# A change to a kernel

A Trainium2 kernel in raw Bass. Each change is traced through the code before it is run; then its result is given, and at the end why.

## The inputs

From the reference program:

~~~python
D_MODEL = 1024
BATCH = 1
SEQ = 512
DEPTH = 2
DEC_BATCH = 8
DEC_SEQ = 1
PAST_LEN = 4096
PAGE_SIZE = 128
N_MIXERS = 2
N_ML = (DEPTH + 1) // 2
N_GD = DEPTH // 2
N_MEM = 256
D_FF = 2816
FFN_RES = 0.5
EPS = 1e-6
ML_HEADS = 4
ML_DV = D_MODEL // ML_HEADS
ML_DQK = ML_DV // 2
ML_CHUNK = 64
ML_PROJ = 2 * ML_HEADS * ML_DQK + 2 * D_MODEL + 2 * ML_HEADS
GD_HEADS = 8
GD_DK = 128
GD_DV = D_MODEL // GD_HEADS
GD_CONV = 4
GD_CHUNK = 64
GD_QKV = 2 * GD_HEADS * GD_DK + GD_HEADS * GD_DV
GD_PROJ = GD_QKV + GD_HEADS * GD_DV + 2 * GD_HEADS
XA_HEADS = 4
XA_DH = D_MODEL // XA_HEADS
kernel_name = 'hybrid_mlstm_gdn_macaron_memory_step'
~~~

The reference program's inputs, by name, type and shape:

~~~text
x_prompt: float32 [1, 512, 1024]
x_sample: float32 [8, 1, 1024]
mem_prompt: float32 [1, 256, 1024]
cache_mem_k: float32 [2, 8, 256, 4, 256]
cache_mem_v: float32 [2, 8, 256, 4, 256]
state_mlstm_C: float32 [1, 8, 4, 128, 256]
state_mlstm_n: float32 [1, 8, 4, 128]
state_mlstm_m: float32 [1, 8, 4]
state_gdn_S: float32 [1, 8, 8, 128, 128]
state_gdn_conv: float32 [1, 8, 3, 3072]
g_ffn1: float32 [2, 1024]
ffn1_w_gate: float32 [2, 1024, 2816]
ffn1_w_up: float32 [2, 1024, 2816]
ffn1_w_down: float32 [2, 2816, 1024]
g_mix: float32 [2, 1024]
ml_w_in: float32 [1, 1024, 3080]
ml_b_i: float32 [1, 4]
ml_b_f: float32 [1, 4]
ml_g_head: float32 [1, 1024]
ml_w_out: float32 [1, 1024, 1024]
gd_w_in: float32 [1, 1024, 4112]
gd_conv_w: float32 [1, 4, 3072]
gd_a_log: float32 [1, 8]
gd_dt_bias: float32 [1, 8]
gd_g_out: float32 [1, 128]
gd_w_out: float32 [1, 1024, 1024]
g_xattn: float32 [2, 1024]
g_mem: float32 [2, 1024]
xa_w_q: float32 [2, 1024, 1024]
xa_w_k: float32 [2, 1024, 1024]
xa_w_v: float32 [2, 1024, 1024]
xa_w_o: float32 [2, 1024, 1024]
g_ffn2: float32 [2, 1024]
ffn2_w_gate: float32 [2, 1024, 2816]
ffn2_w_up: float32 [2, 1024, 2816]
ffn2_w_down: float32 [2, 2816, 1024]
g_final: float32 [1024]
~~~

## The kernel

This version passes the check below. Parts that the changes do not touch are left out, as marked.

~~~python
from contextlib import ExitStack, contextmanager
import concourse.bass as bass
from concourse import mybir
ALU = mybir.AluOpType
ACT = mybir.ActivationFunctionType
AX = mybir.AxisListType
F32 = mybir.dt.float32
F32R = mybir.dt.float32r
BF16 = mybir.dt.bfloat16
P = 128
D = 1024
KC = D // P
LP = 512
NS = 8
T = LP + NS
TH = T // 2
FF = 2816
FC = FF // P
FH = FC // 2
NTG = 5
TG = T // NTG
NMEM = 256
MT = NMEM // P
XH = 4
# ... lines 25 to 27 left out
GH = 8
EPS = 1e-6
TB = LP // P
# ... lines 31 to 33 left out
        self.eng, self.sem, self.base, self.k, self.i, self.per = eng, sem, 0, 0, None, 0
    def link(self, ins):
        self.k += 1
        ins.then_inc(self.sem, 1)
        n = self.base + self.k
        self.eng.wait_ge(self.sem, n if self.i is None else self.i * self.per + n)
    @contextmanager
    def loop(self, count, per):
        self.base, self.k, self.per = self.base + self.k, 0, per
# ... lines 43 to 46 left out
        self.base, self.k, self.i = self.base + count * per, 0, None
class Steps:
    def __init__(self, sem, names):
        self.sem, self.n, self.at = sem, len(names), {x: k + 1 for k, x in enumerate(names)}
        assert len(self.at) == self.n
        self.told = 0
    def done(self, ins, *name, r=0):
        assert self.told % self.n + 1 == self.at[name], (name, self.told)
        self.told += 1
        ins.then_inc(self.sem, 1)
    def wait(self, eng, *name, r=0):
        eng.wait_ge(self.sem, r * self.n + self.at[name])
def halves(ap):
    return ap.rearrange("p (a b) -> p a b", a=2)
def program(nc, a, o):
    with ExitStack() as ctx:
        def sb(name, shape, dt=F32):
            return ctx.enter_context(nc.sbuf_tensor(name, shape, dt))
        def sem(name):
            return ctx.enter_context(nc.semaphore(name))
        x = sb("x", [P, KC, T])
        base_xg = nc.sbuf_base
        xg_hi = sb("xg_hi", [P, KC, T], F32R)
        xg_lo = sb("xg_lo", [P, KC, T], F32R)
        fg = nc.alloc_sbuf_tensor_at("fg", [P, KC, T], F32, offset=base_xg)
        base_raw = nc.sbuf_base
        raw = sb("raw", [P, 4, FH * P])
        w_hi = sb("w_hi", [P, 2, FH * P], F32R)
        w_lo = sb("w_lo", [P, 2, FH * P], F32R)
        base_R = nc.sbuf_base
        R = sb("R", [P, T])
        ssq = sb("ssq", [P, T])
        base_sq = nc.sbuf_base
        sq = sb("sq", [P, 2, T])
        base_tmp = nc.sbuf_base
        tmp = sb("tmp", [P, 3, T + 4])
# ... lines 83 to 85 left out
        ident = sb("ident", [P, P])
# ... lines 87 to 91 left out
        cols = sb("cols", [P, 97])
        convw = sb("convw", [P, 96])
        msq = sb("msq", [TG, NTG])
        rtok = sb("rtok", [TG, NTG])
# ... lines 96 to 99 left out
        base = nc.sbuf_base
# ... lines 101 to 114 left out
        AT_HID, AT_T = 12288, room - 2 * 4 * 4 * TH * 4
        assert AT_HID + FC * T * 4 <= AT_T
        wS = nc.alloc_sbuf_tensor_at("wS", [P, 4, 4, P], F32, offset=base)
        wq7 = nc.alloc_sbuf_tensor_at("wq7", [P, 2, 4, P], F32R, offset=base + 8192)
        hid = nc.alloc_sbuf_tensor_at("hid", [P, FC, T], F32, offset=base + AT_HID)
        hid_lo = nc.alloc_sbuf_tensor_at("hid_lo", [P, FC, T], F32R, offset=base + AT_HID)
        Bf = nc.alloc_sbuf_tensor_at("Bf", [P, KC, T], F32, offset=base + AT_HID + 4 * T * 4)
# ... lines 122 to 127 stand in the diff
        def hid_high():
            at_t = lambda t, k: base + AT_T + t * 4 * TH * 4 + (k // 2) * 4 * 4 * TH * 4 + (k % 2) * T * 4
            at = ([base + T * 4 * k for k in range(3)] + [at_t(0, k) for k in range(4)] + [at_t(3, k) for k in range(4)]
                  + [base_keep + 400 * 4, base + 6240, base + 6240 + T * 4]
                  + [at_t(1, k) for k in range(4)] + [at_t(2, k) for k in range(4)])
            return [nc.alloc_sbuf_tensor_at(f"hid_hi{n}", [P, T], F32R, offset=p) for n, p in enumerate(at)]
        hid_hi = hid_high()
        ACC = ctx.enter_context(nc.psum_tensor("ACC", [P, 4, 512], F32))
        M = ctx.enter_context(nc.psum_tensor("M", [P, 4, 512], F32))
        w_in = [sem(f"w_in{s}") for s in range(4)]
        w_hi_done = sem("w_hi_done")
        w_split = sem("w_split")
        mm_done = sem("mm_done")
        acc_free = sem("acc_free")
# ... lines 142 to 152 left out
        t_b = sem("t_b")
# ... lines 154 to 157 left out
        xg_hi_done = sem("xg_hi_done")
        xg_ready = sem("xg_ready")
        sq_done = sem("sq_done")
        ssq_added = sem("ssq_added")
        nrm_tok = sem("nrm_tok")
        nrm_ms = sem("nrm_ms")
        nrm_pow = sem("nrm_pow")
        nrm_bc = sem("nrm_bc")
# ... lines 166 to 168 left out
        ins_done = sem("ins_done")
# ... lines 170 to 175 left out
        def gcol(name, c):
            return cols[:, vec_at[name] + c:vec_at[name] + c + 1]
# ... lines 178 to 203 left out
        def ffn(which, l, gain_after):
# ... lines 205 to 214 left out
            dp = phase(f"ffn{which}_{l}_down", "down", 2 * KC, FH, down, gain=gain_after, res=n_res[0], factor=0.5,
                       ff=n_ff[0])
# ... lines 217 to 228 left out
        ML_QK, ML_V, ML_O = [phase(name, "proj", 8, KC, by4(cols_src(a["ml_w_in"][0][:, at * P:(at + 8) * P])),
                                   norm=n_norm[0] if at == 0 else None, n0=at)
# ... lines 231 to 260 left out
        xin_s = put("xin_s", [NS, D])
        vec_in = put("vec_in", [97, P])
        conv_in = put("conv_in", [96, P])
# ... lines 264 to 361 left out
        xs = keep[:, 0:264].rearrange("p (n t) -> p n t", n=24)
# ... lines 363 to 374 left out
        def pe_unit(pe, ph, j, i, extra=None, apart=True):
# ... lines 376 to 381 left out
            first, last = (j % 2 == 0, j % 2 == 1) if ph.per_tile == 2 else (True, True)
# ... lines 383 to 390 left out
            for n, (k, these) in enumerate(order):
                wh = w_hi[:, slot, k * P:(k + 1) * P]
                wl = w_lo[:, slot, k * P:(k + 1) * P]
# ... lines 394 to 407 left out
        def pe_norm_tok(pe, r):
            pe.wait_ge(ssq_added, (KC - 1) * (r + 1))
            for g in range(NTG):
                mm = pe.matmul(M[0:TG, 0, g:g + 1], ssq[:, g * TG:(g + 1) * TG], ones[:, 0:1], start=True, stop=True)
            mm.then_inc(nrm_tok, 1)
# ... lines 413 to 418 left out
        def pe_phase(pe, ph, before={}, mid={}, low={}, second=None):
# ... lines 420 to 456 left out
        def sp_phase(sp, ph, first=True, others=True, after={}):
            def unit(i, j):
                u = ph.u0 + j
                if not (isinstance(i, int) and u + 4 * i < 4):
                    sp.wait_ge(w_split, i * 4 + (u - 3))
                if ph.kind == "down" and isinstance(i, int) and i == 0:
                    Q.sp_room(sp, ph.ff, j)
                sp.dma_start(raw[:, j, 0:ph.kn * P].rearrange("p (k c) -> p k c", c=P), ph.src(i, j)).then_inc(w_in[j], 16)
# ... lines 465 to 477 left out
        def act_split(act, ph, i, j, d):
            u, q = ph.u0 + j + d, ph
            n = q.kn * P
            act.wait_ge(w_in[(j + d) % 4], i * 16 + 16 * (u // 4 + 1))
            if d == 2:
                act.wait_ge(mm_done, i * 4 + (u - 1))
            act.activation(w_hi[:, j % 2, 0:n], raw[:, (j + d) % 4, 0:n], ACT.Copy).then_inc(w_hi_done, 1)
        def dve_split(dve, ph, i, j, d):
            u = ph.u0 + j + d
            n = ph.kn * P
            dve.wait_ge(w_hi_done, i * 4 + (u + 1))
            dve.tensor_tensor(w_lo[:, j % 2, 0:n], raw[:, (j + d) % 4, 0:n], w_hi[:, j % 2, 0:n].bitcast(F32),
                              ALU.subtract).then_inc(w_split, 1)
        def split_next(split, eng, ph, j):
# ... lines 492 to 495 left out
            if split is act_split:
                eng.wait_ge(w_in[j - 2], 16 * (u // 4 + 1))
                eng.wait_ge(mm_done, u - 1)
                eng.activation(w_hi[:, s, 0:n], raw[:, j - 2, 0:n], ACT.Copy).then_inc(w_hi_done, 1)
            else:
                eng.wait_ge(w_hi_done, u + 1)
                eng.tensor_tensor(w_lo[:, s, 0:n], raw[:, j - 2, 0:n], w_hi[:, s, 0:n].bitcast(F32),
                                  ALU.subtract).then_inc(w_split, 1)
        def act_chunk(act, c, res, gain, ready):
            ready()
            to = fg if gain == "g_final" else xg_hi
            act.activation(to[:, c, :], x[:, c, :], ACT.Copy, scale=gcol(gain, c)).then_inc(xg_hi_done, 1)
            if c == 0:
                act.activation(ssq[:], x[:, c, :], ACT.Square).then_inc(sq_done, 1)
            else:
                if c > 2:
                    act.wait_ge(ssq_added, (KC - 1) * res + c - 2)
                elif res > 0:
                    act.wait_ge(ssq_added, (KC - 1) * res)
                act.activation(sq[:, c % 2, :], x[:, c, :], ACT.Square).then_inc(sq_done, 1)
        def dve_chunk(dve, c, res, gain):
            dve.wait_ge(xg_hi_done, KC * res + c + 1)
            dve.scalar_tensor_tensor(xg_lo[:, c, :], x[:, c, :], gcol(gain, c), xg_hi[:, c, :].bitcast(F32),
                                     ALU.mult, ALU.subtract).then_inc(xg_ready, 1)
        def pool_chunks(pool, res):
            for c in range(1, KC):
                pool.wait_ge(sq_done, KC * res + c + 1)
# ... lines 523 to 528 stand in the diff
            dve_mean(dve, r)
            dve_spread(dve, own, r)
        def dve_mean(dve, r):
            dve.wait_ge(nrm_tok, r + 1)
            dve.tensor_scalar(msq[:], M[0:TG, 0, 0:NTG], 1.0 / D, EPS, ALU.mult, ALU.add).then_inc(nrm_ms, 1)
        def dve_spread(dve, own, r):
            dve.wait_ge(nrm_bc, r + 1)
            own.link(dve.tensor_copy(R[:, 0:4 * TG], M[:, 1, 0:4 * TG]))
            own.link(dve.tensor_copy(R[:, 4 * TG:T], M[:, 2, 0:TG]))
        def acc_of(pair):
            return ACC[:, 2 * pair:2 * pair + 2, 0:TH]
        def act_phase(act, ph, after={}, first_write=None, first={}):
            its = ph.units // 4
            assert not after or its == 2
            def step(i, j, last):
# ... lines 544 to 546 left out
                if ph.res is not None and (ph.kind == "out" or j % 2 == 1):
# ... lines 548 to 550 left out
                    act_chunk(act, c, ph.res, ph.gain, lambda: act.wait_ge(acc_free, ph.t0 + c + 1))
# ... lines 552 to 568 left out
        def conv_silu(act, q):
# ... lines 570 to 572 left out
            act.activation(gp[:, CONV[q], 0:LP], sq[:, q % 2, 0:LP], ACT.Silu).then_inc(cv_silu, 1)
            if q < 16:
                if q == 0:
                    act.wait_ge(nrm_tok, GD_K.norm + 1)
                if q >= 2:
                    gd_pe.wait(act, "sq", q - 2)
                act.wait_ge(cv_silu, q + 1)
                gd_act.done(act.activation(sqb(q), gp[:, CONV[q], 0:LP], ACT.Square), "sq", q)
        def dve_phase(dve, own, ph, after={}, first={}):
# ... lines 582 to 612 left out
            def unit_step(i, j, last):
# ... lines 614 to 623 left out
                if ph.res is not None:
# ... lines 625 to 629 left out
                    dve.scalar_tensor_tensor(halves(x[:, c, :]), y, ph.factor, halves(x[:, c, :]),
                                             ALU.mult, ALU.add).then_inc(acc_free, 1)
                    if ph.gain != "g_final":
                        dve_chunk(dve, c, ph.res, ph.gain)
                elif ph.kind == "q":
                    n = 4 * i + j
                    dve.tensor_tensor(halves(tmp[:, 2, 0:T]), acc_of(pair), halves(R[:]), ALU.mult).then_inc(acc_free, 1)
                    dve.wait_ge(acc_free, tau1 + 4 * i)
# ... lines 638 to 644 left out
                elif ph.kind in ("proj", "projz"):
                    to = {"proj": pm, "projz": gp}[ph.kind]
                    n = i * 4 + (ph.n0 + j)
                    dst = to[:, bass.ds(n, 1), :].rearrange("p o (a b) -> p (o a) b", a=2)
                    dve.tensor_tensor(dst, acc_of(pair), halves(R[:]), ALU.mult).then_inc(acc_free, 1)
                elif ph.kind == "memkv":
                    to = kT if ph.n0 == 0 else vT
                    dve.tensor_copy(to[:, 4 * i + j, :], ACC[:, 2 * pair, 0:NMEM]).then_inc(acc_free, 1)
# ... lines 653 to 686 left out
        def dve_loop(own, dve, lo, hi, per):
            own.base, own.k, own.per = own.base + own.k - lo * per, 0, per
# ... lines 689 to 691 left out
                assert own.k == per, (own.k, per)
            own.base, own.k, own.i = own.base + hi * per, 0, None
        def steps(name, names):
# ... lines 695 to 702 stand in the diff
        g_split = sem("g_split")
        g_hi = sem("g_hi")
        g_in = sem("g_in")
# ... lines 706 to 726 left out
        def loads_of_setup():
            f = [(xin_s[:], a["x_sample"][:, 0, :])]
            at = 0
            for name in ("g_ffn1", "g_mix", "g_xattn", "g_mem", "g_ffn2", "g_final", "ml_g_head"):
                n = KC * (1 if name == "g_final" else a[name].shape[0])
                src = a[name].rearrange("(c p) -> c p", p=P) if name == "g_final" else a[name].rearrange("l (c p) -> (l c) p", p=P)
                f.append((vec_in[at:at + n, :], src))
                at += n
            f.append((vec_in[96:97, :], a["gd_g_out"]))
            f.append((conv_in[:], a["gd_conv_w"][0].rearrange("j (c p) -> (j c) p", p=P)))
            for n, v in enumerate(["ml_b_i", "ml_b_f", "gd_a_log", "gd_dt_bias"]):
# ... lines 738 to 749 stand in the diff
                             w[:, c0 + k * n:c0 + (k + 1) * n].rearrange("(k p) c -> p k c", p=P)).then_inc(g_in, 16)
        def x_bank(b):
            return (ACC if b < 2 else M)[:, 2 * (b % 2):2 * (b % 2) + 2, :]
        def pe_setup(pe):
            def block(b):
                pe.wait_ge(x_in[b], 16)
                for c in range(KC):
                    mm = pe.transpose(x_bank(b)[:, c // 4, (c % 4) * P:(c % 4 + 1) * P], xin[:, b, c * P:(c + 1) * P], ident[:])
                su_pe.done(mm, "x", b)
# ... lines 759 to 773 stand in the diff
            return x_bank(b)[:, half, :].rearrange("p (c t) -> p c t", c=4)
        def dve_setup(dve, own):
            def block(b):
                su_pe.wait(dve, "x", b)
                su_dve.done(dve.tensor_copy(x_to(b, 0), x_from(b, 0)), "x", b)
            own.link(dve.memset(tmp[:], 0.0))
# ... lines 780 to 793 stand in the diff
        def act_setup(act):
# ... lines 795 to 810 stand in the diff
        def first_split_dve(dve, u):
            dve.wait_ge(w_hi_done, u + 1)
            dve.tensor_tensor(w_lo[:, u, 0:KC * P], raw[:, u, 0:KC * P], w_hi[:, u, 0:KC * P].bitcast(F32),
                              ALU.subtract).then_inc(w_split, 1)
        def pool_setup(pool, own):
            own.link(pool.memset(masks[:, 2, :], 0.0))
            su_pool.done(pool.affine_select(out=ident[:], in_=masks[:, 2, :], compare_op=ALU.not_equal, fill=1.0, base=0,
# ... lines 818 to 839 left out
        class Quads:
# ... lines 841 to 894 left out
            def sp(self, sp, ph, m0=2, m1=NP):
                f = ph.ff
                for m in range(m0, m1):
                    if m < 4:
                        sp.wait_ge(w_split, ph.u0 + m)
# ... lines 900 to 918 left out
            def product(self, pe, u, name):
# ... lines 920 to 923 left out
                    pe.matmul(out, w[:, 0, k], lo, start=False, stop=False, skip_group_check=True)
                    mm = pe.matmul(out, w[:, 1, k], hi, start=False, stop=k == 3, skip_group_check=True)
# ... lines 926 to 932 stand in the diff
                pe.wait_ge(acc_free, ph.t0 + 4)
                pe.wait_ge(t_ready, 4 * f + 1)
# ... lines 935 to 945 left out
            def pe_pair(self, pe, f, u, i=None):
# ... lines 947 to 967 left out
                snapped(3)
                self.product(pe, u, "7")
# ... lines 970 to 977 stand in the diff
                    for d in range(2):
                        self.pe_pair(pe, f, 4 + d, i)
                for u in (NP - 2, NP - 1):
                    self.pe_pair(pe, f, u)
                pe.wait_ge(q_post, self.post(f, NP - 1, "22"))
                self.product(pe, NP - 1, "4")
            def high(self, act, ph, u, group):
                f = ph.ff
# ... lines 986 to 994 left out
                    act.wait_ge(q_mm, self.made(f, u - 1, "4"))
                elif group != "4" and u >= 3:
# ... lines 997 to 1003 stand in the diff
            def low(self, dve, ph, u, group):
# ... lines 1005 to 1019 stand in the diff
                dve.wait_ge(t_b, KC * f + (4 if t == 0 else KC))
                if t in (1, 3):
                    dve.wait_ge(t_f, 4 * f + t)
                a, b, op = [(b12, b11, ALU.subtract), (b22, Tf[:, 0], ALU.add), (b22, b12, ALU.add),
                            (b21, Tf[:, 1], ALU.subtract)][t]
                dve.tensor_tensor(Tf[:, t], a, b, op).then_inc(t_f, 1)
# ... lines 1026 to 1075 stand in the diff
                self.low(dve, ph, 2, "63")
                self.dve_t_low(dve, f, 3)
            def total(self, dve, f, u, name):
                self.raw_wait(dve, f, u)
                if u > 2:
                    dve.wait_ge(q_split, self.split(f, u - 1, "57" if name == "57" else "63"))
                q = lambda n: self.quarter(u, n)
                if name == "57":
                    dve.tensor_tensor(wS[:, 0:2], q("21").unsqueeze(1).to_broadcast([P, 2, 4, P]), wraw[:, u % 2, 1:3],
                                      ALU.subtract).then_inc(q_sum, 1)
                    return
                dve.wait_ge(q_sum, self.summed(f, u, "57" if name == "6" else "6"))
                a, b = {"6": (q("11"), wS[:, 0]), "3": (q("12"), wS[:, 2])}[name]
                dve.tensor_tensor(wS[:, 2 if name == "6" else 3], a, b, ALU.subtract).then_inc(q_sum, 1)
            def keep_part(self, act, ph, u, n):
# ... lines 1091 to 1093 left out
                if u < 4:
                    act.wait_ge(acc_free, ph.t0 + 4)
                else:
                    act.wait_ge(q_post, self.post(f, u - 2, "22"))
                act.activation(snap[:, u % 2, n - 1], self.bank(u, name), ACT.Copy).then_inc(q_snap, 1)
            def silu(self, act, f, u, t):
# ... lines 1100 to 1103 left out
                act.activation(sq[:, t], sq[:, t], ACT.Silu).then_inc(silu_done, 1)
            def hid_high(self, act, f, n):
# ... lines 1106 to 1114 left out
                act.activation(hid_hi[n][:], hid[:, n], ACT.Copy).then_inc(hid_hi_done, 1)
# ... lines 1116 to 1118 left out
            def down_high(self, act, ph, j):
                dn = ph.next
                act.wait_ge(w_in[j], 16 * (dn.u0 // 4 + 1))
                act.wait_ge(q_mm, self.made(ph.ff, NP - 1, "67"[j]))
                act.activation(w_hi[:, j, 0:FH * P], raw[:, j, 0:FH * P], ACT.Copy).then_inc(w_hi_done, 1)
            def down_low(self, dve, ph, j):
                dn = ph.next
                dve.wait_ge(w_hi_done, dn.u0 + j + 1)
                dve.wait_ge(q_mm, self.made(ph.ff, NP - 1, "34"[j]))
                dve.tensor_tensor(w_lo[:, j, 0:FH * P], raw[:, j, 0:FH * P], w_hi[:, j, 0:FH * P].bitcast(F32),
                                  ALU.subtract).then_inc(w_split, 1)
# ... lines 1130 to 1162 left out
            def c1(self, dve, f, u):
# ... lines 1164 to 1166 left out
                dve.tensor_tensor(halves(self.to(u, 0)), sums, snap[:, u % 2, 0:3:2], ALU.add).then_inc(q_post, 1)
            def c11(self, dve, f, u):
                dve.wait_ge(q_mm, self.made(f, u, "2"))
                dve.wait_ge(q_snap, self.snapped(f, u, 1))
                dve.tensor_tensor(self.to(u, 0)[:, 0:TH], self.bank(u, "2"), snap[:, u % 2, 0], ALU.add).then_inc(q_post, 1)
            def c12(self, dve, f, u):
                dve.wait_ge(q_mm, self.made(f, u, "3"))
                dve.wait_ge(q_snap, self.snapped(f, u, 3))
                dve.tensor_tensor(self.to(u, 0)[:, TH:T], self.bank(u, "3"), snap[:, u % 2, 2], ALU.add).then_inc(q_post, 1)
            def c22(self, dve, f, u):
                dve.wait_ge(q_mm, self.made(f, u, "7"))
                dve.wait_ge(q_snap, self.snapped(f, u, 2))
                dve.tensor_tensor(self.to(u, 1)[:, TH:T], self.bank(u, "7"), snap[:, u % 2, 1], ALU.add).then_inc(q_post, 1)
            def c21(self, dve, f, u):
                dve.wait_ge(q_mm, self.made(f, u, "4"))
                dve.tensor_tensor(self.to(u, 1)[:, 0:TH], self.bank(u, "4"), self.scale(u, 1)[:, 0:TH], ALU.mult).then_inc(q_post, 1)
            def to(self, u, t):
                return hid[:, u - 1 + t] if u % 2 else sq[:, t]
            def scale(self, u, t):
# ... lines 1186 to 1189 left out
            def half2(self, dve, f, u):
                self.scaled_wait(dve, f, u, 1)
                dve.wait_ge(q_post, self.post(f, u, "22"))
                y = self.to(u, 1)[:, TH:T]
                dve.tensor_tensor(y, y, self.scale(u, 1)[:, TH:T], ALU.mult)
            def full1(self, dve, f, u):
                self.scaled_wait(dve, f, u, 0)
# ... lines 1197 to 1205 stand in the diff
                        self.low(dve, ph, u, "63")
                        self.low(dve, ph, u, "57")
                        self.half2(dve, f, u - 1)
                    self.total(dve, f, u + 1, "57")
# ... lines 1210 to 1212 left out
                    self.total(dve, f, u + 1, "6")
# ... lines 1214 to 1242 left out
        Q = Quads()
# ... lines 1244 to 1247 left out
        def pool_cache(pool, l, phs):
            for n in range(2 * NS):
                if n < RING:
                    pool.wait_ge(mm_done, phs[1].u0)
# ... lines 1252 to 1256 left out
                src = a["cache_mem_k" if n < NS else "cache_mem_v"][l, n % NS].rearrange("(m p) h d -> p m (h d)", p=P)
                pool.dma_start(cache[:, s], src).then_inc(c_in[s], 16)
        def cache_wait(eng, l, n):
            eng.wait_ge(c_in[n % RING], 16 * (l * (2 * NS // RING) + n // RING + 1))
        def sp_mem(sp, l, phs):
            if l >= 0:
                sp.wait_ge(mm_done, phs[0].u0)
# ... lines 1264 to 1269 left out
        def act_mem(act, own, l, ready):
            def squares():
                ready()
                act.wait_ge(at_in, 16 * (l + 1))
                for m in range(MT):
                    ins = act.activation(memT[:].rearrange("p c m -> p (c m)")[:, m * D:(m + 1) * D], memN[:, m, :],
                                         ACT.Square, accum_out=macc[:, m:m + 1])
                at_act.done(ins, "msq")
# ... lines 1278 to 1313 left out
        def pe_kv_natural(pe, l, n):
            src = kT if n < 2 else vT
# ... lines 1316 to 1482 left out
        def dve_scores(dve, own, l):
# ... lines 1484 to 1507 left out
            def spaced():
                at_pe.wait(dve, "pT8", r=l)
                own.link(dve.memset(pd[:], 0.0))
                for m in range(MT):
                    src = ACC[:, 3, m * 32:(m + 1) * 32].rearrange("p (b h) -> p h b", h=XH)
# ... lines 1513 to 1582 left out
        class MLstm:
# ... lines 1584 to 1599 left out
            gain = cols[:, vec_at["ml_g_head:0"]:vec_at["ml_g_head:0"] + KC]
# ... lines 1601 to 1609 left out
            def sq(self):
# ... lines 1611 to 1747 left out
            def squares(self, pe, h):
                halved = h < MLH - 1
                if halved:
                    ml_pool.wait(pe, "sa", h)
                else:
                    ml_act.wait(pe, "sq", h)
                for b in range(TB):
                    for e in range(1 if halved else 2):
                        mm = pe.matmul(M[:, 3, 4 + b:5 + b], self.sq()[:, e * TB + b], ones[:, 0:1],
                                       start=e == 0, stop=halved or e == 1)
                ml_pe.done(mm, "nsq", h)
# ... lines 1759 to 1764 left out
            def pe(self, pe):
                self.squares(pe, MLH - 1)
                ml_dve.wait(pe, "cp", MLH - 1)
                for c in range(KC):
                    mm = pe.transpose(M[0:NS, c // 4, (c % 4) * P:(c % 4 + 1) * P], pm[:, 8 + c, LP:T], ident[:])
                ml_pe.done(mm, "v8")
                ml_dve.wait(pe, "n", MLH - 2)
                self.spread(pe, MLH - 1)
                ml_pool.wait(pe, "yl", MLH - 2)
                ml_dve.wait(pe, "y8")
# ... lines 1775 to 1792 left out
            def act_hooks(self, act, own):
# ... lines 1794 to 1844 left out
                def squares(h):
                    ml_pe.wait(act, "num", h)
                    if h > 0:
                        ml_pe.wait(act, "nsq", h - 1)
                    ml_act.done(act.activation(self.sq(), M[:, 0:2, :].rearrange("p e (b t) -> p (e b) t", b=TB), ACT.Square), "sq", h)
# ... lines 1850 to 1865 left out
                first = {2 * h + 1: lambda h=h: squares(h) for h in range(MLH)}
# ... lines 1867 to 1907 left out
            def dve_hooks(self, dve, own):
# ... lines 1909 to 1993 left out
                first = {2 * h: lambda h=h: probs(h) for h in range(MLH)}
# ... lines 1995 to 2024 left out
            def dve(self, dve, own):
                t8 = lambda n: ml_t8[:, n, 0:32].rearrange("p (h b) -> p h b", h=MLH)
                heb = lambda n: ml_t8[:, n, :].rearrange("p (h e b) -> p h e b", h=MLH, e=2)
                cb = lambda n: ml_t8[:, n, :].rearrange("p (c b) -> p c b", b=NS)
                last = MLH - 1
                def gated(h):
                    ml_act.wait(dve, "sig", h)
                    ml_dve.wait(dve, "n", h)
                    z = pm[:, 16 + 2 * h:18 + 2 * h, 0:LP]
                    ml_dve.done(dve.tensor_tensor(z, z, pm[:, 8 + 2 * h:10 + 2 * h, 0:LP], ALU.mult), "y", h)
                self.means(dve, own, last)
                gated(last - 1)
                own.link(dve.tensor_copy(ml_t8[:, 9, :], M[:, 3, 64:128]))
                own.link(dve.tensor_tensor(t8(10), heb(9)[:, :, 0, :], heb(9)[:, :, 1, :], ALU.add))
                ml_dve.done(dve.scalar_tensor_tensor(t8(10), t8(10), 1.0 / 256, t8(5), ALU.mult, ALU.add), "ms8")
                ml_act.wait(dve, "r8")
                own.link(dve.reciprocal(t8(11), t8(11)))
                own.link(dve.tensor_tensor(heb(0), heb(7), t8(11).unsqueeze(2).to_broadcast([P, MLH, 2, NS]), ALU.mult))
                own.link(dve.tensor_tensor(cb(0), cb(0), self.gain.unsqueeze(2).to_broadcast([P, KC, NS]), ALU.mult))
                ml_act.wait(dve, "sig", last)
                own.link(dve.tensor_tensor(cb(0), cb(0), pm[:, 16:24, LP:T], ALU.mult))
                ml_pe.wait(dve, "v8")
                own.link(dve.tensor_copy(ml_y_hi[:, :, LP:T], cb(0)))
                ml_dve.done(dve.tensor_tensor(ml_y_lo[:, :, LP:T], cb(0), ml_y_hi[:, :, LP:T].bitcast(F32), ALU.subtract), "y8")
                self.normed(dve, last)
                gated(last)
                z = pm[:, 16 + 2 * last:18 + 2 * last, 0:LP]
                ml_act.wait(dve, "yh", last)
                c = slice(2 * last, 2 * last + 2)
                ml_dve.done(dve.tensor_tensor(ml_y_lo[:, c, 0:LP], z, ml_y_hi[:, c, 0:LP].bitcast(F32), ALU.subtract), "yl", last)
# ... lines 2055 to 2113 left out
        MLX = MLstm()
# ... lines 2115 to 2170 left out
        class Gdn:
# ... lines 2172 to 2347 left out
            def pe(self, pe):
# ... lines 2349 to 2389 left out
                def xt6(n):
                    def ready(g):
                        gd_act.wait(pe, "Y6", n, g)
                        gd_dve.wait(pe, "XT5", n, g)
# ... lines 2394 to 2396 left out
                def u(c):
                    def ready(g):
                        gd_dve.wait(pe, "XT6", c, g)
                        if c > 0:
                            gd_dve.wait(pe, "r", c, g)
                            gd_dve.wait(pe, "n", c - 1, g)
                    src = uu if c > 0 else vNc
# ... lines 2404 to 2554 left out
            def act(self, act, own):
                def values(n):
# ... lines 2557 to 2562 left out
                    for h in range(GH):
                        if h % 4 == 0:
                            gd_pe.wait(act, "v", n, h // 4)
                        ins = act.activation(vNc[:, h, :], M[:, 2 * (h // 4), (h % 4) * P:(h % 4 + 1) * P], ACT.Copy,
                                             scale=self.lnk[:, n * GH + h:n * GH + h + 1])
# ... lines 2568 to 2791 left out
            def dve(self, dve, own):
                hs = lambda g: slice(4 * g, 4 * g + 4)
                ts = lambda c: slice(c * P, (c + 1) * P)
                gain = cols[:, 96:97]
# ... lines 2796 to 3000 left out
        def act_final(act):
            act.wait_ge(nrm_pow, NRES + 1)
            for b in (1, 3):
                fi_pe.wait(act, "t", b)
                fi_act.done(act.activation(yf[:, b, :].rearrange("p (a c) -> p a c", a=2), fi_bank(b), ACT.Copy,
                                           scale=rfin[:, b:b + 1]), "y", b)
# ... lines 3007 to 3043 left out
        def pe_attention(pe, l, phs):
# ... lines 3045 to 3050 left out
            pe_phase(pe, phs[3], mid={0: lambda: at_dve.wait(pe, "yl", XH - 1, r=l)})
# ... lines 3052 to 3068 left out
        def _(sp):
# ... lines 3070 to 3095 left out
            Q.sp(sp, FF21[0])
# ... lines 3097 to 3099 left out
            GDX.sp_end(sp)
        @block.tensor
# ... lines 3102 to 3110 stand in the diff
            pe_phase(pe, ML_O, mid=g, low=low)
            MLX.pe(pe)
            mid, low = MLX.pe_updates(pe)
# ... lines 3114 to 3122 stand in the diff
            pe_phase(pe, GD_V, mid=v)
            pe_phase(pe, GD_Z, mid=z)
            GDX.pe(pe)
            mid, low = GDX.pe_rows(pe)
# ... lines 3127 to 3135 stand in the diff
            own = Own(act, act_own)
            act_loads(act)
            act_setup(act)
            for ph in FF10:
                if ph.kind == "gateup":
                    Q.act(act, ph, None)
                else:
                    act_phase(act, ph)
            qk, v, g, first = MLX.act_hooks(act, own)
# ... lines 3145 to 3167 left out
            for ph in FF21:
                if ph.kind == "gateup":
                    Q.act(act, ph, phases[phases.index(ph) - 1])
# ... lines 3171 to 3173 left out
        @block.vector
        def _(dve):
            own = Own(dve, dve_own)
# ... lines 3177 to 3183 stand in the diff
            dve_phase(dve, own, ML_QK, after=qk)
            dve_phase(dve, own, ML_V, after=v)
            dve_phase(dve, own, ML_O, after=g, first=first)
# ... lines 3187 to 3205 left out
            for ph in FF21:
                if ph.kind == "gateup":
                    Q.dve(dve, own, ph)
                else:
                    dve_phase(dve, own, ph)
            dve_final(dve, own)
        @block.gpsimd
# ... lines 3213 to 3219 stand in the diff
            pool_mem(pool, 0)
            pool_cache(pool, 0, XA0)
            pool_chunks(pool, 3)
            pool_chunks(pool, 4)
            pool_chunks(pool, 5)
            GDX.pool(pool, own)
            pool_chunks(pool, 6)
# ... lines 3227 to 3258 left out
~~~

## The check

Each version is built for the chip and then run in the instruction-level simulator with its race detector on. The run must end, and the outputs must be finite and agree with the reference within bounds. A version can fail by a data race, a semaphore race, a deadlock, NaN or inf, wrong values, a read of memory that it has not written, or a refusal by the build. The simulator fills memory that was never written with NaN and refuses most reads of bytes that still belong to an earlier tile.

## Change 1, to the kernel above

~~~diff
--- before.py
+++ after.py
@@ -122,6 +122,8 @@
         Tf = nc.alloc_sbuf_tensor_at("Tf", [P, 4, 4, TH], F32, offset=base + AT_HID + 12 * T * 4)
         T_hi = nc.alloc_sbuf_tensor_at("T_hi", [P, 4, 4, TH], F32R, offset=base + AT_T)
         T_lo = nc.alloc_sbuf_tensor_at("T_lo", [P, 4, 4, TH], F32R, offset=base + AT_T + 4 * 4 * TH * 4)
+        w2_hi = nc.alloc_sbuf_tensor_at("w2_hi", [P, KC * P], F32R, offset=base + AT_T + 3 * 4 * TH * 4)
+        w2_lo = nc.alloc_sbuf_tensor_at("w2_lo", [P, KC * P], F32R, offset=base + AT_T + 7 * 4 * TH * 4)
         wraw = nc.alloc_sbuf_tensor_at("wraw", [P, 2, 4, 4, P], F32, offset=base_raw)
         wq = nc.alloc_sbuf_tensor_at("wq", [P, 7, 2, 4, P], F32R, offset=base_raw + 16384)
         snap = nc.alloc_sbuf_tensor_at("snap", [P, 2, 3, TH], F32, offset=base_tmp)
@@ -523,6 +525,8 @@
                 if c > 1:
                     pool.wait_ge(ssq_added, (KC - 1) * res + c - 1)
                 pool.tensor_tensor(ssq[:], ssq[:], sq[:, c % 2, :], ALU.add).then_inc(ssq_added, 1)
+            pool_power(pool, res)
+        def pool_power(pool, res):
             pool.wait_ge(nrm_ms, res + 1)
             pool.tensor_tensor(rtok[:], msq[:], mhalf[0:TG, 0:NTG], ALU.pow).then_inc(nrm_pow, 1)
         def dve_norm(dve, own, r):
@@ -695,8 +699,8 @@
             return Steps(sem(name), [n if isinstance(n, tuple) else (n,) for n in names])
         def zeros40(n):
             return pick[0:40, 0:1].to_broadcast([40, n])
-        su_pe = steps("su_pe", [("x", b) for b in range(TB)] + ["vec"])
-        su_dve = steps("su_dve", [("x", b) for b in range(TB)] + ["vec", "xs"])
+        su_pe = steps("su_pe", [("x", b) for b in range(TB)] + ["vec", "conv"])
+        su_dve = steps("su_dve", [("x", b) for b in range(TB)] + ["xs", "conv"])
         su_act = steps("su_act", [("x", b) for b in range(TB)])
         su_pool = steps("su_pool", ["ident", "gm", "const"])
         x_in = [sem(f"x_in{b}") for b in range(TB)]
@@ -738,12 +742,14 @@
                 f.append((small[0:a[v].shape[1], n:n + 1], a[v].rearrange("o h -> h o")))
             return f
         SETUP = loads_of_setup()
+        NVEC = 9
+        vec_done = sem("vec_done")
         def sp_setup(sp):
             for b in range(TB):
                 sp.dma_start(xin[:, b, :], a["x_prompt"][0, b * P:(b + 1) * P, :]).then_inc(x_in[b], 16)
         def act_loads(act):
-            for dst, src in SETUP:
-                act.dma_start(dst, src).then_inc(ins_done, 16)
+            for n, (dst, src) in enumerate(SETUP):
+                act.dma_start(dst, src).then_inc(vec_done if n < NVEC else ins_done, 16)
         def sp_gate(sp, w, c0, n):
             for k, at in ((0, 0), (1, 32)):
                 sp.dma_start(gm_raw[:, :, at:at + n],
@@ -759,15 +765,17 @@
             su_pool.wait(pe, "ident")
             for b in range(TB):
                 block(b)
-            pe.wait_ge(ins_done, 16 * len(SETUP))
-            su_dve.wait(pe, "x", 2)
-            pe.transpose(M[:, 0, 0:97], vec_in[:], ident[0:97, 0:97])
-            pe.transpose(M[:, 0, 128:224], conv_in[:], ident[0:96, 0:96])
+            pe.wait_ge(vec_done, 16 * NVEC)
+            su_dve.wait(pe, "x", 0)
+            pe.transpose(ACC[:, 0, 0:97], vec_in[:], ident[0:97, 0:97])
             for c in range(KC):
-                mm = pe.transpose(M[:, 0, 256 + c * NS:256 + (c + 1) * NS], xin_s[:, c * P:(c + 1) * P], ident[0:NS, 0:NS])
+                mm = pe.transpose(ACC[:, 0, 256 + c * NS:256 + (c + 1) * NS], xin_s[:, c * P:(c + 1) * P], ident[0:NS, 0:NS])
             su_pe.done(mm, "vec")
-            su_dve.wait(pe, "x", TB - 1)
+            su_dve.wait(pe, "xs")
             su_act.wait(pe, "x", TB - 1)
+        def pe_conv(pe):
+            pe.wait_ge(ins_done, 16 * (len(SETUP) - NVEC))
+            su_pe.done(pe.transpose(M[:, 1, 416:512], conv_in[:], ident[0:96, 0:96]), "conv")
         def x_to(b, half):
             return x[:, 4 * half:4 * half + 4, b * P:(b + 1) * P]
         def x_from(b, half):
@@ -780,14 +788,23 @@
             for b in range(TB):
                 block(b)
             su_pe.wait(dve, "vec")
-            own.link(dve.tensor_copy(cols[:], M[:, 0, 0:97]))
-            su_dve.done(dve.tensor_copy(convw[:], M[:, 0, 128:224]), "vec")
-            su_dve.done(dve.tensor_copy(x[:, :, LP:T], M[:, 0, 256:256 + KC * NS].rearrange("p (c t) -> p c t", t=NS)), "xs")
+            own.link(dve.tensor_copy(cols[:], ACC[:, 0, 0:97]))
+            su_dve.done(dve.tensor_copy(x[:, :, LP:T], ACC[:, 0, 256:256 + KC * NS].rearrange("p (c t) -> p c t", t=NS)), "xs")
+            first_split_dve(dve, 0)
+            def squares(c):
+                dve.wait_ge(sq_done, c + 1)
+                if c > 1:
+                    dve.wait_ge(ssq_added, c - 1)
+                dve.tensor_tensor(ssq[:], ssq[:], sq[:, c % 2, :], ALU.add).then_inc(ssq_added, 1)
             for c in range(KC):
-                if c == 3:
-                    first_split_dve(dve, 0)
                 dve_chunk(dve, c, 0, "g_ffn1:0")
-            first_split_dve(dve, 1)
+                if c == 1:
+                    first_split_dve(dve, 1)
+                if c > 1:
+                    squares(c - 1)
+            su_pe.wait(dve, "conv")
+            su_dve.done(dve.tensor_copy(convw[:], M[:, 1, 416:512]), "conv")
+            squares(KC - 1)
             su_pool.wait(dve, "const")
             dve.tensor_copy(two_r[:], two[:])
             own.link(dve.tensor_copy(ident_r[:], ident[0:40, 0:40]))
@@ -795,16 +812,20 @@
             for b in range(TB):
                 su_pe.wait(act, "x", b)
                 su_act.done(act.activation(x_to(b, 1), x_from(b, 1), ACT.Copy), "x", b)
+            first_split_act(act, 0)
             su_dve.wait(act, "xs")
             su_act.wait(act, "x", TB - 1)
-            for c in range(KC):
-                if c == 3:
-                    first_split_act(act, 0)
-                act.activation(xg_hi[:, c, :], x[:, c, :], ACT.Copy, scale=gcol("g_ffn1:0", c)).then_inc(xg_hi_done, 1)
+            def squares(c):
                 if c > 2:
                     act.wait_ge(ssq_added, c - 2)
                 act.activation(ssq[:] if c == 0 else sq[:, c % 2, :], x[:, c, :], ACT.Square).then_inc(sq_done, 1)
-            first_split_act(act, 1)
+            for c in range(KC):
+                act.activation(xg_hi[:, c, :], x[:, c, :], ACT.Copy, scale=gcol("g_ffn1:0", c)).then_inc(xg_hi_done, 1)
+                if c == 1:
+                    first_split_act(act, 1)
+                if c > 0:
+                    squares(c - 1)
+            squares(KC - 1)
         def first_split_act(act, u):
             act.wait_ge(w_in[u], 16)
             act.activation(w_hi[:, u, 0:KC * P], raw[:, u, 0:KC * P], ACT.Copy).then_inc(w_hi_done, 1)
@@ -926,7 +947,7 @@
                 mm.then_inc(q_mm, 1)
             def pe_first(self, pe, ph):
                 f = ph.ff
-                pe.wait_ge(acc_free, ph.t0 + 3)
+                pe.wait_ge(acc_free, ph.t0 + 1)
                 pe.wait_ge(q_split, self.holds(f, 2, "1"))
                 self.product(pe, 2, "1")
                 self.product(pe, 2, "2")
@@ -970,8 +991,9 @@
                 if last:
                     split("2")
                     self.product(pe, u, "2")
-            def pe(self, pe, ph):
+            def pe(self, pe, ph, first=False):
                 f = ph.ff
+                self.pe_plain(pe, ph, first)
                 self.pe_first(pe, ph)
                 self.pe_pair(pe, f, 3)
                 with pe.Fori(1, NP // 2 - 2) as i:
@@ -997,7 +1019,7 @@
                     act.wait_ge(q_mm, max(self.made(f, u - 1, name) for name in group))
                 elif group == "12":
                     act.wait_ge(w_split, ph.u0 + 4)
-                    act.wait_ge(mm_done, ph.u0 + 3)
+                    act.wait_ge(mm_done, ph.u0 + 1)
                 elif group != "4" or u == 3:
                     act.wait_ge(mm_done, ph.u0 + 4)
                 act.activation(self.part(u, group, 0), self.source(u, group), ACT.Copy).then_inc(q_high, 1)
@@ -1005,15 +1027,24 @@
                 dve.wait_ge(q_high, self.split(ph.ff, u, group))
                 dve.tensor_tensor(self.part(u, group, 1), self.source(u, group), self.part(u, group, 0).bitcast(F32),
                                   ALU.subtract).then_inc(q_split, 1)
-            def act_x(self, act, ph, prev):
-                if prev is None:
+            def third_high(self, act, ph, first):
+                if first:
                     su_pool.wait(act, "const")
+                    su_pe.wait(act, "conv")
                 else:
                     act.wait_ge(mm_done, ph.u0)
+                act.wait_ge(w_in[2], 16 * (ph.u0 // 4 + 1))
+                act.activation(w2_hi[:], raw[:, 2, 0:KC * P], ACT.Copy).then_inc(w_hi_done, 1)
+            def third_low(self, dve, ph):
+                dve.wait_ge(w_hi_done, ph.u0 + 3)
+                dve.tensor_tensor(w2_lo[:], raw[:, 2, 0:KC * P], w2_hi[:].bitcast(F32), ALU.subtract).then_inc(w_split, 1)
+            def act_x(self, act, gain):
                 for c in range(KC):
-                    act.activation(Bf[:, c], x[:, c, :], ACT.Copy, scale=gcol(prev.gain if prev else "g_ffn1:0", c)).then_inc(t_b, 1)
-            def act_t(self, act, f, t):
+                    act.activation(Bf[:, c], x[:, c, :], ACT.Copy, scale=gcol(gain, c)).then_inc(t_b, 1)
+            def act_t(self, act, ph, f, t):
                 act.wait_ge(t_f, 4 * f + t + 1)
+                if t == 3:
+                    act.wait_ge(mm_done, ph.u0 + 3)
                 act.activation(T_hi[:, t], Tf[:, t], ACT.Copy).then_inc(t_hi, 1)
             def dve_t(self, dve, f, t):
                 b11, b12, b21, b22 = [Bf[:, 4 * i:4 * i + 4, h * TH:h * TH + TH] for i in range(2) for h in range(2)]
@@ -1026,50 +1057,131 @@
             def dve_t_low(self, dve, f, t):
                 dve.wait_ge(t_hi, 4 * f + t + 1)
                 dve.tensor_tensor(T_lo[:, t], Tf[:, t], T_hi[:, t].bitcast(F32), ALU.subtract).then_inc(t_ready, 1)
+            def plain_bank(self, j):
+                return M[:, 2:4, 0:TH] if j == 2 else acc_of(j % 2)
+            def plain(self, pe, j, k, h):
+                m = slice(h * TH, h * TH + TH)
+                kk = slice(k * P, k * P + P)
+                wh, wl = (w2_hi[:, kk], w2_lo[:, kk]) if j == 2 else (w_hi[:, j % 2, kk], w_lo[:, j % 2, kk])
+                out = self.plain_bank(j)[:, h]
+                pe.matmul(out, wh, xg_hi[:, k, m], start=k == 0, stop=False)
+                pe.matmul(out, wh, xg_lo[:, k, m], start=False, stop=False)
+                return pe.matmul(out, wl, xg_hi[:, k, m], start=False, stop=k == KC - 1)
+            def pe_plain(self, pe, ph, first):
+                f, r, u0, t0 = ph.ff, ph.norm, ph.u0, ph.t0
+                def both(j, k):
+                    for h in range(2):
+                        mm = self.plain(pe, j, k, h)
+                    if k == KC - 1:
+                        mm.then_inc(mm_done, 1)
+                def ready(k):
+                    pe.wait_ge(xg_ready, KC * r + k + 1)
+                pe.wait_ge(w_split, u0 + 1)
+                if first:
+                    for k in range(2):
+                        ready(k)
+                        both(0, k)
+                    pe.wait_ge(w_split, u0 + 2)
+                    for k in range(2):
+                        both(1, k)
+                    for k in range(2, KC):
+                        if k == 4:
+                            pe_conv(pe)
+                        ready(k)
+                        for j in range(2):
+                            both(j, k)
+                else:
+                    pe.wait_ge(acc_free, t0 - 1)
+                    for k in range(KC):
+                        ready(k)
+                        both(0, k)
+                    pe_norm_tok(pe, r)
+                    pe.wait_ge(w_split, u0 + 2)
+                    pe.wait_ge(acc_free, t0)
+                    for h in range(2):
+                        for k in range(KC):
+                            mm = self.plain(pe, 1, k, h)
+                    mm.then_inc(mm_done, 1)
+                for j in (2, 3):
+                    pe.wait_ge(w_split, u0 + j + 1)
+                    if j == 3:
+                        pe.wait_ge(acc_free, t0 + 2)
+                    for h in range(2):
+                        for k in range(KC):
+                            if first and (j, h, k) == (2, 0, 2):
+                                pe_norm_tok(pe, r)
+                            if (j, h, k) == ((2, 1, 2) if first else (2, 0, 1)):
+                                self.pe_spread(pe, r)
+                            mm = self.plain(pe, j, k, h)
+                    mm.then_inc(mm_done, 1)
+            def pe_spread(self, pe, r):
+                pe.wait_ge(nrm_pow, r + 1)
+                for g in range(NTG):
+                    out = M[:, 1, g * TG:(g + 1) * TG] if g < 4 else M[:, 0, P:P + TG]
+                    mm = pe.matmul(out, rtok[:, g:g + 1].to_broadcast([TG, P]), ident[0:TG, 0:TG], start=True, stop=True)
+                mm.then_inc(nrm_bc, 1)
+            def dve_spread(self, dve, own, r):
+                dve.wait_ge(nrm_bc, r + 1)
+                own.link(dve.tensor_copy(R[:, 0:4 * TG], M[:, 1, 0:4 * TG]))
+                own.link(dve.tensor_copy(R[:, 4 * TG:T], M[:, 0, P:P + TG]))
             def act_plain(self, act, ph, prev):
-                f = ph.ff
-                self.act_x(act, ph, prev)
-                act_split(act, ph, 0, 0, 2)
-                self.act_t(act, f, 0)
-                self.act_t(act, f, 1)
-                self.act_t(act, f, 2)
+                f, first = ph.ff, prev is None
+                self.third_high(act, ph, first)
+                self.act_x(act, "g_ffn1:0" if first else prev.gain)
+                for t in range(2 if first else 3):
+                    self.act_t(act, ph, f, t)
+                act_split(act, ph, 0, 1, 2)
                 act.wait_ge(acc_free, ph.t0 + 1)
                 act.activation(tmp[:, 1, 0:T], tmp[:, 0, 0:T], ACT.Silu).then_inc(silu_done, 1)
-                act_split(act, ph, 0, 1, 2)
-                self.act_t(act, f, 3)
+                if first:
+                    self.act_t(act, ph, f, 2)
                 self.high(act, ph, 2, "12")
                 self.high(act, ph, 2, "4")
+                self.act_t(act, ph, f, 3)
                 act.wait_ge(acc_free, ph.t0 + 3)
                 act.activation(tmp[:, 1, 0:T], tmp[:, 0, 0:T], ACT.Silu).then_inc(silu_done, 1)
                 self.high(act, ph, 2, "57")
                 self.high(act, ph, 2, "63")
-            def dve_plain(self, dve, own, ph):
+            def dve_plain(self, dve, own, ph, first):
                 f, r = ph.ff, ph.norm
                 def gate(n):
                     dve.wait_ge(mm_done, ph.u0 + 2 * n + 1)
-                    dve.tensor_tensor(halves(tmp[:, 0, 0:T]), acc_of(0), halves(R[:]), ALU.mult).then_inc(acc_free, 1)
+                    dve.tensor_tensor(halves(tmp[:, 0, 0:T]), self.plain_bank(2 * n), halves(R[:]), ALU.mult).then_inc(acc_free, 1)
                 def up(n):
                     dve.wait_ge(mm_done, ph.u0 + 2 * n + 2)
                     dve.wait_ge(silu_done, FC * f + n + 1)
                     dve.tensor_tensor(halves(hid[:, n]), acc_of(1), halves(tmp[:, 1, 0:T]), ALU.mult).then_inc(acc_free, 1)
-                self.dve_t(dve, f, 0)
-                self.dve_t(dve, f, 1)
-                dve_mean(dve, r)
-                dve_split(dve, ph, 0, 0, 2)
-                self.dve_t(dve, f, 2)
-                dve_spread(dve, own, r)
+                self.third_low(dve, ph)
+                if first:
+                    dve_mean(dve, r)
+                    self.dve_t(dve, f, 0)
+                    self.dve_t(dve, f, 1)
+                else:
+                    self.dve_t(dve, f, 0)
+                    self.dve_t(dve, f, 1)
+                    dve_mean(dve, r)
+                    self.dve_t(dve, f, 2)
+                    self.dve_t(dve, f, 3)
+                    self.dve_t_low(dve, f, 0)
+                self.dve_spread(dve, own, r)
                 gate(0)
-                self.dve_t(dve, f, 3)
-                self.dve_t_low(dve, f, 0)
-                dve_split(dve, ph, 0, 1, 2)
-                up(0)
-                self.dve_t_low(dve, f, 1)
+                if first:
+                    dve_split(dve, ph, 0, 1, 2)
+                    up(0)
+                    self.dve_t(dve, f, 2)
+                    self.dve_t(dve, f, 3)
+                    self.dve_t_low(dve, f, 0)
+                    self.dve_t_low(dve, f, 1)
+                else:
+                    self.dve_t_low(dve, f, 1)
+                    dve_split(dve, ph, 0, 1, 2)
+                    up(0)
                 self.total(dve, f, 2, "57")
                 gate(1)
                 self.total(dve, f, 2, "6")
                 self.low(dve, ph, 2, "12")
+                self.total(dve, f, 2, "3")
                 self.dve_t_low(dve, f, 2)
-                self.total(dve, f, 2, "3")
                 self.low(dve, ph, 2, "4")
                 up(1)
                 self.low(dve, ph, 2, "57")
@@ -1197,9 +1309,9 @@
                 dve.wait_ge(q_post, self.post(f, u, "11" if u == NP - 1 else "1"))
                 y = self.to(u, 0)
                 dve.tensor_tensor(y, y, self.scale(u, 0), ALU.mult).then_inc(q_hid if u % 2 else q_gate, 1)
-            def dve(self, dve, own, ph):
+            def dve(self, dve, own, ph, first=False):
                 f = ph.ff
-                self.dve_plain(dve, own, ph)
+                self.dve_plain(dve, own, ph, first)
                 for u in range(2, NP - 1):
                     if u > 2:
                         self.c22(dve, f, u - 1)
@@ -3102,9 +3214,10 @@
         def _(pe):
             pe_setup(pe)
             for ph in FF10:
-                pe_phase(pe, ph)
                 if ph.kind == "gateup":
-                    Q.pe(pe, ph)
+                    Q.pe(pe, ph, True)
+                else:
+                    pe_phase(pe, ph)
             qk, v, g, low = MLX.pe_hooks(pe)
             pe_phase(pe, ML_QK, mid=qk)
             pe_phase(pe, ML_V, mid=v)
@@ -3114,9 +3227,10 @@
             pe_phase(pe, ML_OUT, mid=mid, low=low)
             pe_attention(pe, 0, XA0)
             for ph in FF20 + FF11:
-                pe_phase(pe, ph)
                 if ph.kind == "gateup":
                     Q.pe(pe, ph)
+                else:
+                    pe_phase(pe, ph)
             k, q, v, z = GDX.pe_prepare(pe)
             pe_phase(pe, GD_K, mid=k)
             pe_phase(pe, GD_Q, mid=q)
@@ -3127,9 +3241,10 @@
             pe_phase(pe, GD_OUT, mid=mid, low=low, second=lambda: GDX.second_half(pe))
             pe_attention(pe, 1, XA1)
             for ph in FF21:
-                pe_phase(pe, ph)
                 if ph.kind == "gateup":
                     Q.pe(pe, ph)
+                else:
+                    pe_phase(pe, ph)
             pe_final(pe)
         @block.scalar
         def _(act):
@@ -3177,7 +3292,7 @@
             dve_setup(dve, own)
             for ph in FF10:
                 if ph.kind == "gateup":
-                    Q.dve(dve, own, ph)
+                    Q.dve(dve, own, ph, True)
                 else:
                     dve_phase(dve, own, ph)
             qk, v, g, first = MLX.dve_hooks(dve, own)
@@ -3213,7 +3328,7 @@
         def _(pool):
             own = Own(pool, pool_own)
             pool_setup(pool, own)
-            pool_chunks(pool, 0)
+            pool_power(pool, 0)
             pool_chunks(pool, 1)
             MLX.pool(pool, own)
             pool_chunks(pool, 2)
~~~

### Trace

1. Hunks in order.
   - `w2_hi`, `w2_lo`: new names over `T_hi[:, 3]` and `T_lo[:, 3]`.
   - `pool_power` is split off `pool_chunks`.
   - `su_pe` gains "conv"; `su_dve` loses "vec" and gains "conv".
   - Setup DMAs are divided between `vec_done` and `ins_done`.
   - The vector transposes move to ACC bank 0, and conv moves to M bank 1.
   - DVE does the first sums of squares; ACT's setup is reordered.
   - `pe_first` waits for t0+1, and high "12" waits for u0+1.
   - `third_high`, `third_low`, `plain`, `pe_plain`, `pe_spread` and a local `dve_spread` are new; `act_plain` and `dve_plain` are reordered.
   - The tensor block calls `Q.pe` without `pe_phase` for gateup; Pool calls `pool_power(pool, 0)` in place of `pool_chunks(pool, 0)`.

2. Overlay bytes. One t of `T_hi` is 4\*260\*4 = 4160 B, and `w2_hi` is 8\*128\*4 = 4096 B at offset 3\*4160. `w2_lo` is at 7\*4160, which is `T_lo[:, 3]`. Neither reaches t = 0..2. Can `T_hi[:, 3]` be written while unit 2 reads `w2_hi`? `act_t` has `if t == 3: act.wait_ge(mm_done, ph.u0 + 3)`, and MATMULs complete in program order. `T_lo[:, 3]` follows `t_hi` 4f+4, so both are protected.

3. Who writes w2 before its read? ACT writes `w2_hi` after `w_in[2]`; its increment makes `w_hi_done` u0+3, since the two earlier units gave u0+1 and u0+2. `third_low` waits for u0+3 and makes `w_split` u0+3; PE waits for `w_split` u0+j+1 = u0+3 at j=2. Next, `act_split(act, ph, 0, 1, 2)` is u0+3: it waits for `mm_done` u0+2 and fills slot 1, last read by unit 1. That closes too.

4. Earlier owners of that memory. Non-first calls wait for `mm_done` u0, which covers PE's reads of `hid_hi`. The first call waits for Pool "const" and PE "conv", after every setup transpose. The placement of `xin`, `conv_in` and `two` is left out, so DVE's last setup reads cannot be placed against w2.

5. Setup counts. `SETUP` starts with `xin_s`, seven vectors and `gd_g_out`: 9 = `NVEC`. PE waits for 144 on `vec_done`. The rest is conv plus four `small` entries, 5 DMAs, wait 80. Both are full totals, so the warning of the Trainium skill's DMA page, that two DMAs in flight on one semaphore can fill a partial count, does not apply. Does some other wait still ask for `16 * len(SETUP)` or for `su_dve` "vec"? Lines 818 to 839 are left out; no printed line does.

6. Setup banks. The vector transpose needs ACC bank 0, which DVE read in block 0; `su_dve.wait(pe, "x", 0)` covers it, and ACT reads bank 1. Widths end at 256+64 = 320. PE then waits for "xs", after the copies of `cols` and x, and for ACT's last block. All eight banks are then free of readers.

7. Conv. PE writes M bank 1 columns 416:512 at k=4, and DVE copies them after "conv". `pe_spread` later writes columns 0:416 of the same bank. Can it collide with the copy? It waits for `nrm_pow`, after `nrm_ms`, which `dve_mean` gives after the copy on the same in-order engine. No collision.

8. Setup sums. ACT Square 0 goes to `ssq`, Square 1 to `sq[1]`, Square 2 to `sq[0]`; Square 3 waits for `ssq_added` 1. DVE's add 1 is issued at c=2 and waits for `sq_done` 2. Add 2 waits for `sq_done` 3 and `ssq_added` 1. After the loops, Square 7 waits for 5, and add 7 waits for `sq_done` 8 and `ssq_added` 6. Total is 7, what `pe_norm_tok` asks at r=0. Pool's increments for res=1 wait for `sq_done` 10, far later.

9. Could DVE's wait for "conv" stall PE? PE needs `xg_ready` 4 and `w_split` 2 before k=4. DVE issues all eight chunks and both splits first. ACT needs `ssq_added` 5 at most for Square 7, and DVE has added through 6 before waiting. No cycle.

10. First `pe_plain`. Unit 0 accumulates in ACC 0 and 1, unit 1 in ACC 2 and 3, interleaved. The PSUM page of the Trainium skill makes `first_mm` clear a whole bank by quadrant; each group has its own bank, and `start=k == 0` occurs once in each. Conv's transpose is in M 1. Unit 2 uses M 2 and 3, with token sums and spread in M 0 and 1. The groups remain intact.

11. First-call ring. PE unit 2 needs `w_split` 3 from `third_low`. `pe_norm_tok` gives `nrm_tok`; DVE's mean, Pool's power, and PE's spread at (2,1,2) follow. DVE then reads M 1 and M 0 while PE continues in M 2 and 3. `gate(0)` gives t0+1, ACT's SiLU follows, DVE's split gives `w_split` u0+4 and `up(0)` gives t0+2. PE unit 3 asks exactly for u0+4 and t0+2. It advances.

12. Non-first calls. Unit 0 waits for t0-1 and all eight chunks; unit 1 waits for t0. Norm lies between them. Unit 2 writes M 2 and 3: might an earlier phase still read them? `w_split` u0+3 comes from DVE after its old work and behind ACT's `third_high`, so both queues are past old reads. DVE's four `dve_t` calls need only `t_b` and `t_f`. ACT's t=0..2 precede its split. The spread is at (2,0,1), and its `nrm_ms` comes after `dve_t` 1, with no dependence on unit 2's completion.

13. `pe_first` drops to t0+1. The old t0+3 proved ACC 0 and 1 clear of the old `gate(1)`, not ACC 2 and 3 (t0+4). `gate(1)` now reads M 2 and 3, so t0+1 releases ACC 0 and 1. The remaining products wait for t0+4, as before. `bank` is left out, so this placement is inferred.

14. High "12" drops to u0+1. `wq` starts at 16384; `w_hi` slot 0 at 22528, slot 1 at 28160; `w_lo` slots at 33792 and 39424. The old u0+3 left unit 3 running in slot 1, so "12" cannot touch what unit 3 reads in slot 1. Slot 0 now ends with unit 0. Its overlap with `raw[:, 3]` (16896 to 20992) is covered by `w_split` u0+4. The "4" part of u=2 has no `mm_done` wait of its own; it only follows high "12" on ACT's queue.

15. `wraw`. Its first half ends at 8192 over raw 0 and 1; SP waits for u0+2. Its second half ends at 16384 over raw 1 and 2; SP waits for u0+3, now given by `third_low` after its read of raw 2. Closed.

16. Late order. `act_t` 3 follows high "4"; its `t_f` comes from `dve_t` 3 before `gate(1)` in both branches. DVE's low "12" needs ACT's high "12", which needs the already issued split. `dve_t_low` 2 needs ACT's t=2, issued before high "12". `gate(1)` needs only PE unit 2. The second SiLU waits for t0+3 and reuses `tmp[:, 1]` after `up(0)`. No cycle.

17. Operands. Each bank output is 260 fp32 wide; DVE reads one PSUM tensor per instruction, and Pool touches only SBUF. Legal.

18. No printed fault survives. The riskiest access is `w2_hi` over `T_hi[:, 3]`, closed by the `mm_done` u0+3 wait in `act_t`. Doubt remains in the hidden setup placement, hidden waits on `ins_done` and the hidden bank map. The forecast is a pass.

Verdict before the run: it passes the check (chance of passing: 77 in 100).

### Result

The version passed the check.

## Why change 1 passed

A near version deadlocked:

~~~text
DeadlockException: Deadlock detected!
simulate(): machine quiescent with 8 timeline(s) still parked — deadlock:
  Core 0: DVE waits for ACT, ACT waits for DVE.
  The program has branches, so an instruction said to be still to come may never run.
  Core 0: DVE is stuck at I-19233 (TensorTensor, kernel.py:491): w_hi_done (Sem104) is 3 and must be >= 4. ACT I-15369 (Activation, kernel.py:486) would add 1, but comes 2 instructions after I-15366, where ACT is stuck; 212 more instructions would add to it.
[cut]
~~~

From that version to this one:

~~~diff
--- before.py
+++ after.py
@@ -1129,9 +1129,11 @@
                 self.third_high(act, ph, first)
                 self.act_x(act, "g_ffn1:0" if first else prev.gain)
-                for t in range(3):
+                for t in range(2 if first else 3):
                     self.act_t(act, ph, f, t)
                 act_split(act, ph, 0, 1, 2)
                 act.wait_ge(acc_free, ph.t0 + 1)
                 act.activation(tmp[:, 1, 0:T], tmp[:, 0, 0:T], ACT.Silu).then_inc(silu_done, 1)
+                if first:
+                    self.act_t(act, ph, f, 2)
                 self.high(act, ph, 2, "12")
                 self.high(act, ph, 2, "4")
~~~

The tightest place is the first gate/up phase, where ACT and DVE wait on each other. DVE issues `gate(0)`, and then its `if first:` branch issues `dve_split(dve, ph, 0, 1, 2)` and `up(0)` before `self.dve_t(dve, f, 2)`. ACT must therefore issue its split before waiting for that third `t_f`. It does: `for t in range(2 if first else 3)` stops at t=1, `act_split(act, ph, 0, 1, 2)` follows, and t=2 comes after the first SiLU.

The near version used `range(3)` in both cases. There `act_t` t=2 waits for `t_f` 4f+3, which only DVE's later `dve_t` 2 supplies, while DVE's split waits for `w_hi_done` u0+4, which only ACT's later split supplies. The message shows that DVE wait: `w_hi_done` is 3 and must be 4, and ACT I-15369 would add it but sits behind I-15366. ACT's stuck wait is not printed, but the message says that ACT waits for DVE, and DVE issued `dve_t` 0 and 1 before its split, so of the waits ahead of ACT's split only the t=2 one still needs DVE.

In the other calls DVE issues `dve_t` 2 and 3 before its split, so t=2 may precede ACT's split. The deciding rule comes from the code and the message: each engine's queue is in order, so a wait must not stand ahead of the instruction that the other engine needs in order to satisfy it.

On a chip. No chip run of this version is shown, and a pass in the simulator leaves that open.

The trace in hindsight. The forecast was right, but no step tested the pair that decides it. Step 11 says of the first ring "ACT's SiLU follows" and "It advances" without placing `act_t` 2 against DVE's split. Step 12 checks "ACT's t=0..2 precede its split" for the later calls alone, and step 16 places t=2 before high "12", which holds in the near version too.

Step 17 is false: "Each bank output is 260 fp32 wide". `pe_spread` writes 104 columns, conv 96 and the vector transpose 97.

Steps 4, 5, 13 and 14 leaned on left-out lines or inferred maps. The passing run settles, for the simulator, the setup placement, the hidden waits and the bank map.

To carry over. When a change gives one call its own issue order on two engines, list both queues for that branch and check that every wait's producer is not queued behind a wait that needs this engine's later instruction.
